# A change to a kernel

A Trainium2 kernel in raw Bass. Each change is traced through the code before it is run; then its result is given, and at the end why.

## The inputs

From the reference program:

~~~python
D_MODEL = 1024
BATCH = 1
SEQ = 256
DEPTH = 2
N_MIXERS = 2
N_RG_LAYERS = (DEPTH + 1) // 2
N_NSA_LAYERS = DEPTH // 2
RMS_EPS = 1e-6
D_FF = 4 * D_MODEL
D_RNN = D_MODEL
RG_BLOCKS = 4
RG_BLOCK_W = D_RNN // RG_BLOCKS
CONV_W = 4
RG_C = 8.0
N_HEADS = 16
HEAD_DIM = D_MODEL // N_HEADS
N_KV_GROUPS = 4
HEADS_PER_GROUP = N_HEADS // N_KV_GROUPS
CMP_LEN = 32
CMP_STRIDE = 16
CMP_RATIO = CMP_LEN // CMP_STRIDE
SLC_LEN = 64
N_SELECT = 16
WINDOW = 512
Q_BLOCK = 128
Q_COLS = N_HEADS * HEAD_DIM
KV_COLS = N_KV_GROUPS * HEAD_DIM
GATE_COLS = 3 * N_HEADS
NSA_IN_COLS = Q_COLS + 6 * KV_COLS + GATE_COLS
ALIBI_MAX = 8.0
NEG_INF = -1e30
FORCE_BONUS = 1e4
CHUNK = 64
N_A = DEPTH // 2
N_B = DEPTH - N_A
ALPHA = (2.0 * DEPTH) ** 0.25
BETA = (8.0 * DEPTH) ** -0.25
A_HEAD_DIM = 64
A_HEADS = D_MODEL // A_HEAD_DIM
LORA_W = 64
LORA_A = 64
LORA_G = 128
GN_EPS = 64e-5
B_HEAD_DIM = 64
B_HEADS = D_MODEL // (2 * B_HEAD_DIM)
SUBLN_EPS = 1e-5
REL_BUCKETS = 32
REL_MAX_DIST = 128
def setup_inputs(seed=0):
    out = dict(first_inputs(seed))
    for name, value in second_inputs(seed + 1).items():
        if name != "x":
            out[name + "_2"] = value
    return out
def setup_inputs(seed=0):
    import zlib
    import numpy as np
    out = dict(_drawn_inputs(seed))
    spreads = {}
    factors = {'norm_mix': 4.052,
     'norm_final': 2.861,
     'rg_b_a': 8.0,
     'rg_b_x': 8.0,
     'nsa_b_gate': 51.377,
     'nsa_pe_k': 60.474,
     'nsa_pe_v': 39.862,
     'a_w1_2': 5.345,
     'a_w2_2': 5.247,
     'a_a0_2': 6.697,
     'a_lnx_g_2': 16.612,
     'a_lnx_b_2': 44.118,
     'b_lam_2': 3.976,
     'b_subln_g_2': 5.523,
     'norm_ffn': 3.864}
    for name, (base, spread) in spreads.items():
        noise = np.random.default_rng([zlib.crc32(name.encode()), seed]).standard_normal(out[name].shape)
        drawn = base * np.exp(spread * noise) if base else spread * noise
        out[name] = __import__('jax').numpy.asarray(drawn.astype(out[name].dtype))
    for name, factor in factors.items():
        out[name] = (out[name] * factor).astype(out[name].dtype)
    return out
~~~

## The kernel

This version passes the check below. Parts that the changes do not touch are left out, as marked.

~~~python
import math
from contextlib import ExitStack
import concourse.bass as bass
import numpy as np
from concourse import mybir
P = 128
D = 1024
T = 256
NC = D // P
FF = 4 * D
TILE = 4096
RING = 4
RMS_EPS = 1e-6
LN_EPS = 1e-5
GN_EPS = 64e-5
SUBLN_EPS = 1e-5
DEPTH = 2
ALPHA = (2.0 * DEPTH) ** 0.25
LAMBDA_INIT = 0.8 - 0.6 * math.exp(-0.3 * 1)
HEADS = 16
DH = 64
CMP_LEN, CMP_STRIDE = 32, 16
NCMP = T // CMP_STRIDE - 1
CH = 64
NT = T // CH
LEVELS = 6
KAPPA = math.exp(-0.5)
MASKED = 1e30
MLP_TILES = 2 * FF // 512
TILE_ORDER = (
    ["rg_x0", "rg_x1", "rg_y0", "rg_y1", "rg_gates", "rg_o0", "rg_o1"] + ["mlp0"] * MLP_TILES
    + ["nsa_c", "nsa_w1", "nsa_q0", "nsa_q1", "nsa_k", "nsa_v", "nsa_o0", "nsa_o1"] + ["mlp1"] * MLP_TILES
    + ["rw_k0", "rw_k1", "rw_lora", "rw_r0", "rw_r1", "rw_v0", "rw_v1", "rw_o0", "rw_o1"] + ["mlp2"] * MLP_TILES
    + ["da_q0", "da_q1", "da_k0", "da_k1", "da_v0", "da_v1", "da_o0", "da_o1"] + ["mlp3"] * MLP_TILES)
NTILES = len(TILE_ORDER)
TILE_AT = {name: TILE_ORDER.index(name) for name in dict.fromkeys(TILE_ORDER)}
PARAM_COLS = [("norm_mix0", 8), ("norm_mix1", 8), ("norm_ffn0", 8), ("norm_ffn1", 8), ("norm_final", 8),
# ... lines 38 to 41 left out
PARAM_AT, NPARAM = {}, 0
# ... lines 43 to 45 left out
CONST_COLS = [("dist", T), ("cmp_bias", 2 * 2 * 8 * NCMP), ("cmp_valid", 2), ("ident", P), ("mean_d", P),
              ("mean_head", P), ("seg", T), ("gram_mask", 2 * CH), ("inv_mask", LEVELS * CH),
              ("inv_mask0", CH), ("diag", CH), ("flip", P)]
CONST_AT, NCONST = {}, 0
# ... lines 50 to 52 left out
def slope(h):
    return 2.0 ** (-8.0 * (h + 1) / HEADS)
TURN, NTURN = {}, 0
def _turns(name, n):
    global NTURN
    TURN[name] = NTURN
    NTURN += n
# ... lines 60 to 92 left out
    _turns(_n, _w)
def build(nc, weights, params, consts, t5, x_in, out):
    f32 = mybir.dt.float32
    bf16 = mybir.dt.bfloat16
    ALU = mybir.AluOpType
    ACT = mybir.ActivationFunctionType
    AX = mybir.AxisListType
    ctx = ExitStack()
    with ctx:
        def sb(name, shape, dt=f32):
            return ctx.enter_context(nc.sbuf_tensor(name, shape, dt))
        ring = sb("ring", [P, RING, TILE])
        x = sb("x", [P, NC, T])
        h = sb("h", [P, NC, T])
        work = sb("work", [P, 14, NC * T])
        par = sb("par", [P, NPARAM])
        con = sb("con", [P, NCONST])
        stat = sb("stat", [P, 1, T])
        small = sb("small", [P, 640])
        zeros = sb("zeros", [P, P], bf16)
        psum = ctx.enter_context(nc.psum_tensor("psum", [P, 8, 512], f32))
        tv_dram = nc.dram_tensor("t5_bias", [8, 384], f32, kind="Internal").ap()
        up_relu = work[:, 1, 0:1024].rearrange("p (m t) -> p m t", m=4)
        up_sq = work[:, 1, 1024:2048].rearrange("p (m t) -> p m t", m=4)
        RG_Y, RG_XC, RG_R, RG_I, RG_A, RG_U, RG_HY = 3, 4, 5, 6, 7, 8, 9
        rg_xp = work[:, 10:12, :].rearrange("p a f -> p (a f)")[:, 0:NC * (T + 3)].rearrange("p (c t) -> p c t", c=NC)
        NSA_Q, NSA_O = 2, 10
        nsa_k = work[:, 3, 0:1024].rearrange("p (b c t) -> p b c t", b=2, c=2)
# ... lines 121 to 132 left out
        SM_MAX, SM_SUM, SM_FAC = 448, 464, 480
        SM_CMAX, SM_CSUM, SM_NLAM, SM_GSUB = 496, 528, 560, 562
        SM_LAM, SM_SP = 564, 568
        RW_K, RW_B, RW_SIG, RW_LC, RW_G, RW_R, RW_V, RW_KK, RW_P, RW_TMP = 2, 3, 4, 5, 6, 7, 8, 9, 12, 13
        RW_T1, RW_LM, RW_X, RW_VT, RW_BT, RW_KT = 2, 3, 4, 5, 7, 9
        RW_YO, RW_TMP2, RW_RSTD = 2, 3, 12
        def units(i):
            return work[:, i, :].rearrange("p (c n t) -> p c n t", c=NC, n=NT)
# ... lines 141 to 149 left out
        DA_Q, DA_K, DA_O, DA_SQ, DA_RSTD = 2, 3, 9, 10, 11
# ... lines 151 to 158 left out
        def sig(name):
            if name not in sems:
                sems[name] = ctx.enter_context(nc.semaphore(name))
            return sems[name]
        slot_full = [sig(f"slot_full{i}") for i in range(RING)]
        tile_used = sig("tile_used")
        bank_filled = sig("bank_filled")
        bank_taken = [sig(f"bank_taken{i}") for i in range(8)]
        params_in = sig("params_in")
# ... lines 168 to 170 left out
        def col(name, i=0, n=1):
            at, w = PARAM_AT[name]
            return par[:, at + i:at + i + n]
        def cst(name, parts=slice(0, P)):
            at, w = CONST_AT[name]
            return con[parts, at:at + w]
        def buf(i, n=1):
            return work[:, i:i + n, :].rearrange("p a f -> p (a f)")
        def chunks(i):
            return work[:, i, :].rearrange("p (c t) -> p c t", c=NC)
        def view(ap, pattern):
            return bass.AP(ap.tensor, ap.offset, [list(ap.ap[0])] + [list(d) for d in pattern])
        def bank(q, n=512):
            return psum[:, q % 8, 0:n]
        def bank2(q, a=2):
            return psum[:, q % 8, :].rearrange("p (a t) -> p a t", a=a)
        def read_out(eng, q):
            eng.wait_ge(bank_taken[q % 8], q // 8 + 1)
        def half(i):
            return slice(64 * i, 64 * i + 64)
        class Count:
            def __init__(self, eng):
                self.eng, self.n, self.last = eng, {}, None
            def done(self, ins, name):
                self.n[name] = self.n.get(name, 0) + 1
                self.last = name
                ins.then_inc(sig(name), 1)
            def taken(self, ins, q):
                self.last = f"bank_taken{q % 8}"
                self.n[self.last] = q // 8 + 1
                ins.then_inc(bank_taken[q % 8], 1)
            def settle(self):
                self.eng.wait_ge(sig(self.last), self.n[self.last])
        block = ctx.enter_context(nc.Block())
        @block.sync
        def _(sp):
            sp.dma_start(x[:, :, :], x_in).then_inc(x_loaded, 16)
            sp.dma_start(par[:, :], params).then_inc(params_in, 16)
            sp.dma_start(con[:, :], consts).then_inc(sig("consts_in"), 16)
            sp.dma_start(t5_onehot, t5).then_inc(sig("t5_in"), 16)
            for n in range(RING):
                sp.dma_start(ring[:, n, :], weights[n, :, :]).then_inc(slot_full[n], 16)
            with sp.Fori(1, NTILES // RING) as turn:
                for n in range(RING):
                    sp.wait_ge(tile_used, (turn - 1) * RING + (n + 1))
                    sp.dma_start(ring[:, n, :], weights[turn * RING + n, :, :]).then_inc(slot_full[n], 16)
            sp.wait_ge(sig("out_ready"), 1)
            sp.dma_start(out, h[:, :, :]).then_inc(sig("out_stored"), 16)
            sp.wait_ge(sig("out_stored"), 16)
        @block.tensor
        def _(pe):
            mm = nc.tensor.matmul
            def open_bank(q):
                if q >= 8:
                    pe.wait_ge(bank_taken[q % 8], q // 8)
            def tile_in(n):
                pe.wait_ge(slot_full[n % RING], 16 * (n // RING + 1))
                return ring[:, n % RING, :]
            def norm_mean(q, src, ready=None, count=0):
                if ready:
                    pe.wait_ge(sig(ready), count)
                open_bank(q)
                for c in range(NC):
                    last = mm(bank(q, T), cst("mean_d"), src[:, c, :], start=(c == 0), stop=(c == NC - 1))
                last.then_inc(bank_filled, 1)
            def project(name, q, src, ready=None, count=0):
                if ready:
                    pe.wait_ge(sig(ready), count)
                n = TILE_AT[name]
                w = tile_in(n)
                for m in range(4):
                    if m % 2 == 0:
                        open_bank(q + m // 2)
                    for k in range(NC):
                        last = mm(bank2(q + m // 2)[:, m % 2, :], w[:, k * 512 + m * P:k * 512 + m * P + P],
                                  src[:, k, :], start=(k == 0), stop=(k == NC - 1))
                    if m == 1:
                        last.then_inc(bank_filled, 1)
                last.then_inc(tile_used, 1)
                add_nothing(bank(q + 1)[:, T:T + 1]).then_inc(bank_filled, 1)
            def add_nothing(column):
                return mm(column, zeros[:, 0:P], zeros[:, 0:1], start=False, stop=True,
                          skip_group_check=True)
            def project_tokens(name, q, src):
                w = tile_in(TILE_AT[name])
                for th in range(2):
                    open_bank(q + th)
                    for k in range(NC):
                        last = mm(bank(q + th), src[:, k, th * P:th * P + P], w[:, k * 512:k * 512 + 512],
                                  start=(k == 0), stop=(k == NC - 1))
                    if th == 0:
                        last.then_inc(bank_filled, 1)
                last.then_inc(tile_used, 1)
                add_nothing(bank(q + 1)[:, 0:1]).then_inc(bank_filled, 1)
            def mlp(layer, src):
                n0 = TILE_AT[f"mlp{layer}"]
                up0 = 32 * layer
                for b in range(4):
                    mm(psum[:, b, :], zeros[:, :], view(zeros[:, 0:1], [[0, 512]]), start=True, stop=True)
                with pe.Fori(0, MLP_TILES // 4) as i:
                    for j in range(4):
                        n = n0 + j
                        pe.wait_ge(slot_full[n % RING], (i + (n // RING + 1)) * 16)
                        w = ring[:, n % RING, :]
                        if j % 2 == 0:
                            for m in range(4):
                                for k in range(NC):
                                    last = mm(psum[:, 4 + m, 0:T], w[:, k * 512 + m * P:k * 512 + m * P + P],
                                              src[:, k, :], start=(k == 0), stop=(k == NC - 1))
                                if m < 3:
                                    last.then_inc(sig("up_filled"), 1)
                            last.then_inc(tile_used, 1)
                            add_nothing(psum[:, 7, 0:1]).then_inc(sig("up_filled"), 1)
                        else:
                            for m in range(4):
                                pe.wait_ge(sig("up_squared"), i * 8 + (up0 + 4 * (j // 2) + m + 1))
                                for o in range(NC):
                                    last = mm(psum[:, o // 2, (o % 2) * T:(o % 2) * T + T],
                                              w[:, m * D + o * P:m * D + o * P + P], up_sq[:, m, :],
                                              start=False, stop=True, skip_group_check=True)
                            last.then_inc(tile_used, 1)
                add_nothing(psum[:, 3, 0:1]).then_inc(sig("mlp_summed"), 1)
            pe.wait_ge(params_in, 16)
            pe.wait_ge(sig("consts_in"), 16)
            pe.wait_ge(sig("t5_in"), 16)
            pe.wait_ge(sig("zeroed"), 1)
            mm(psum[0:8, TURN["tv"] % 8, 0:384], col("rel_bias", 0, 8)[0:32, :], t5_onehot,
               start=True, stop=True).then_inc(bank_filled, 1)
            norm_mean(TURN["rms0"], chunks(0), "norm_sq", 1)
            project("rg_x0", TURN["rg_x"], h, "normed", 1)
# ... lines 301 to 303 left out
            w = tile_in(TILE_AT["rg_gates"])
# ... lines 305 to 313 left out
                                      start=(k == 0), stop=(k == 1))
                    if (blk, g) != (3, 1):
                        last.then_inc(bank_filled, 1)
            last.then_inc(tile_used, 1)
            add_nothing(bank(q)[:, T:T + 1]).then_inc(bank_filled, 1)
            project("rg_o0", TURN["rg_o"], chunks(RG_HY), "rg_hy", 2)
            project("rg_o1", TURN["rg_o"] + 2, chunks(RG_HY))
            norm_mean(TURN["rms1"], chunks(0), "norm_sq", 2)
            pe.wait_ge(sig("normed"), 2)
            mlp(0, h)
            q = TURN["lam"]
            open_bank(q)
            pe.wait_ge(sig("lam_prod"), 1)
            mm(bank(q, 2), cst("mean_d", slice(0, 64)), small[0:64, SM_LAM:SM_LAM + 2],
               start=True, stop=True).then_inc(bank_filled, 1)
            norm_mean(TURN["rms2"], chunks(0), "norm_sq", 3)
            project("nsa_c", TURN["c_in"], h, "normed", 3)
            w = tile_in(TILE_AT["nsa_w1"])
# ... lines 332 to 337 left out
                        last = mm(psum[half(hf), q % 8, kv * 32:kv * 32 + 2 * NCMP],
                                  w[half(hf), (kv * CMP_LEN + l) * DH:(kv * CMP_LEN + l + 1) * DH],
                                  c_blocks[half(hf), kv, l, :], start=(l == 0), stop=(l == CMP_LEN - 1))
            last.then_inc(tile_used, 1)
            add_nothing(bank(q)[:, 32:33]).then_inc(bank_filled, 1)
            q = TURN["gate"]
            open_bank(q)
# ... lines 345 to 390 left out
            def nsa_scores(u):
                j, hf = u // 2, u % 2
                c = j // 4
                for th in range(2):
                    q = TURN[("score", u)] + th
                    open_bank(q)
                    for br in range(2):
                        last = mm(bank(q)[:, br * T:br * T + P * (th + 1)],
                                  chunks(NSA_Q)[half(hf), j, th * P:th * P + P],
                                  nsa_k[half(hf), br, c, 0:P * (th + 1)], start=True, stop=True)
                    last.then_inc(bank_filled, 1)
            def nsa_transposes(u):
                pe.wait_ge(sig("probs_scaled"), 2 * u + 2)
                for br in range(2):
                    q = TURN[("pT", u)] + br
                    open_bank(q)
                    for at, th, kb in ((0, 0, 0), (1, 1, 0), (2, 1, 1)):
                        last = nc.tensor.transpose(bank(q)[:, at * P:at * P + P],
                                                   nsa_s[:, u % 2, th, br, kb * P:kb * P + P], cst("ident"))
                    last.then_inc(bank_filled, 1)
# ... lines 411 to 439 left out
            project("nsa_o0", TURN["nsa_o"], chunks(NSA_O))
            project("nsa_o1", TURN["nsa_o"] + 2, chunks(NSA_O))
            norm_mean(TURN["rms3"], chunks(0), "norm_sq", 4)
            pe.wait_ge(sig("normed"), 4)
            mlp(1, h)
            norm_mean(TURN["rms4"], chunks(0), "norm_sq", 5)
            def lora_up(q, w, at, n, out_rows, src, ready):
                pe.wait_ge(sig("mixed"), ready)
                open_bank(q)
                for k in range(NC):
                    last = mm(psum[out_rows, q % 8, 0:T], w[:, at + k * n:at + k * n + n], src[:, k, :],
                              start=(k == 0), stop=(k == NC - 1))
                last.then_inc(bank_filled, 1)
            def lora_down(q0, w, at, rows, hid, hid_turn, last_of_tile=False):
# ... lines 454 to 460 left out
                    if m % 2 and (last_of_tile is False or m < NC - 1):
                        last.then_inc(bank_filled, 1)
                if last_of_tile:
                    last.then_inc(tile_used, 1)
                    add_nothing(bank(q)[:, T:T + 1]).then_inc(bank_filled, 1)
            def head_sums(q0, src, ready=None, counts=None):
                for i in range(4):
                    q = q0 + i
                    if ready:
                        pe.wait_ge(sig(ready), counts[i])
                    open_bank(q)
                    mm(bank(q), cst("mean_head"), src[:, i * 512:i * 512 + 512],
                       start=True, stop=True).then_inc(bank_filled, 1)
            def per_unit(q, c0, fn, width):
                open_bank(q)
                for c in range(c0, c0 + 512 // (NT * width)):
                    for tc in range(NT):
                        for hf in range(2):
                            at = ((c - c0) * NT + tc) * width
                            lhsT, rhs = fn(half(hf), c, tc)
                            last = mm(psum[half(hf), q % 8, at:at + width], lhsT, rhs, start=True, stop=True)
                last.then_inc(bank_filled, 1)
# ... lines 483 to 485 left out
            w = tile_in(TILE_AT["rw_lora"])
# ... lines 487 to 498 left out
            def swap(src):
                return lambda hf, c, tc: (src[hf, c, tc * CH:tc * CH + CH], cst("diag")[hf, :])
# ... lines 501 to 544 left out
                def heads(q, terms):
                    open_bank(q)
                    for c in range(NC):
                        for i, term in enumerate(terms):
                            for hf in range(2):
                                lhsT, rhs = term(half(hf), c)
                                last = mm(psum[half(hf), q % 8, c * CH:c * CH + CH], lhsT, rhs,
                                          start=(i == 0), stop=(i == len(terms) - 1))
                    last.then_inc(bank_filled, 1)
# ... lines 554 to 569 left out
            def layer_norm(q, n):
                norm_mean(q, x)
                norm_mean(q + 1, chunks(0), "norm_sq", 5 + n)
            read_out(pe, TURN["rw_o"] + 3)
            layer_norm(TURN["ln0"], 1)
            pe.wait_ge(sig("normed"), 6)
            mlp(2, x)
            pe.wait_ge(sig("mlp_added"), 3)
            layer_norm(TURN["ln1"], 2)
            project("da_q0", TURN["da_q"], x, "normed", 7)
# ... lines 580 to 592 left out
            for u in range(10):
# ... lines 594 to 609 left out
                if u >= 2:
# ... lines 611 to 616 left out
                    mm(bank(q)[:, P:T], v1, da_pT[:, u % 2, T:T + P],
                       start=False, stop=True).then_inc(bank_filled, 1)
            for i in range(4):
                q = TURN["subln"] + i
                pe.wait_ge(sig("da_sq"), i + 1)
                open_bank(q)
                mm(bank(q), cst("mean_d"), buf(DA_SQ)[:, i * 512:i * 512 + 512],
                   start=True, stop=True).then_inc(bank_filled, 1)
            project("da_o0", TURN["da_o"], chunks(DA_O), "da_out", 4)
            project("da_o1", TURN["da_o"] + 2, chunks(DA_O))
            read_out(pe, TURN["da_o"] + 3)
            layer_norm(TURN["ln2"], 3)
            pe.wait_ge(sig("normed"), 8)
            mlp(3, x)
            pe.wait_ge(sig("mlp_added"), 4)
            layer_norm(TURN["ln3"], 4)
        @block.scalar
        def _(act):
            own = Count(act)
            done, settle = own.done, own.settle
            A = nc.scalar.activation
            def filled(q):
                act.wait_ge(bank_filled, q + 1)
            def taken(ins, q):
                own.taken(ins, q)
            def square_norm():
                done(A(chunks(0), x[:, :, :], ACT.Square), "norm_sq")
            def root_norm(n):
                act.wait_ge(sig("norm_recip"), n)
                done(A(stat[:, 0, 0:T], stat[:, 0, 0:T], ACT.Sqrt), "norm_rstd")
            def mlp(layer):
                with act.Fori(0, MLP_TILES // 4) as i:
                    for m in range(8):
                        act.wait_ge(sig("up_filled"), i * 8 + (32 * layer + m + 1))
                        A(up_relu[:, m % 4, :], psum[:, 4 + m % 4, 0:T], ACT.Relu).then_inc(sig("up_relu"), 1)
            q = TURN["tv"]
            filled(q)
            taken(A(tv_rows[0:8, :], psum[0:8, q % 8, 0:384], ACT.Copy), q)
            act.wait_ge(x_loaded, 16)
            square_norm()
            act.wait_ge(sig("sp_abs"), 1)
            done(A(small[:, SM_SP:SM_SP + 8], small[:, SM_SP:SM_SP + 8], ACT.Exp, scale=-1.0), "sp_exp")
            root_norm(1)
            act.wait_ge(sig("conv_padded"), 1)
            for i in range(4):
                q = TURN["rg_x"] + i
# ... lines 663 to 684 left out
            for i in range(2):
                act.wait_ge(sig("rg_sq"), i + 1)
                u = buf(RG_U)[:, i * 1024:i * 1024 + 1024]
                done(A(u, u, ACT.Sqrt), "rg_root")
            read_out(act, TURN["rg_o"] + 3)
            square_norm()
            root_norm(2)
            mlp(0)
            q = TURN["lam"]
            filled(q)
            taken(A(small[:, SM_LAM:SM_LAM + 2], bank(q, 2), ACT.Exp, scale=float(D)), q)
            act.wait_ge(sig("mlp_added"), 1)
            square_norm()
            root_norm(3)
# ... lines 699 to 727 left out
            for u in range(17):
# ... lines 729 to 737 left out
                if u >= 1:
                    v = u - 1
                    if v >= 2:
                        if v % 2 == 0:
                            act.wait_ge(sig("pv_half"), (v - 2) // 2 + 1)
                        else:
                            filled(TURN[("pv", (v - 2) // 2)])
# ... lines 745 to 748 left out
            read_out(act, TURN["nsa_o"] + 3)
            square_norm()
            root_norm(4)
            mlp(1)
            act.wait_ge(sig("mlp_added"), 2)
            square_norm()
            root_norm(5)
# ... lines 756 to 825 left out
            for i in range(4):
                s = slice(i * 512, i * 512 + 512)
                act.wait_ge(sig("gn_recip"), i + 1)
                done(A(buf(RW_RSTD)[:, s], buf(RW_RSTD)[:, s], ACT.Sqrt), "gn_rstd")
            def layer_norm(n):
                read_out(act, TURN[f"ln{n - 1}"])
                square_norm()
                root_norm(5 + n)
            layer_norm(1)
            mlp(2)
            layer_norm(2)
            for i in range(4):
                q = TURN["da_q"] + i
# ... lines 839 to 872 left out
            for i in range(4):
                s = slice(i * 512, i * 512 + 512)
                act.wait_ge(sig("da_recip"), i + 1)
                done(A(buf(DA_RSTD)[:, s], buf(DA_RSTD)[:, s], ACT.Sqrt), "da_rstd")
            layer_norm(3)
            mlp(3)
            layer_norm(4)
        @block.vector
        def _(dve):
            own = Count(dve)
            done, settle, taken = own.done, own.settle, own.taken
            V = nc.vector
            def filled(q):
                dve.wait_ge(bank_filled, q + 1)
            def step(ins):
                done(ins, "vector_step")
            def recip_norm(q, eps):
                filled(q)
                taken(V.tensor_scalar(stat[:, 0, 0:T], bank(q, T), eps, None, ALU.add), q)
                settle()
                done(V.reciprocal(stat[:, 0, 0:T], stat[:, 0, 0:T]), "norm_recip")
            def rms_norm(q, n, g, dst):
                recip_norm(q, RMS_EPS)
                dve.wait_ge(sig("norm_rstd"), n)
                for c in range(NC):
                    ins = V.scalar_tensor_tensor(dst[:, c, :], x[:, c, :], col(g, c), stat[:, 0, 0:T],
                                                 ALU.mult, ALU.mult)
                done(ins, "normed")
            def layer_norm(q, n, last=False):
                filled(q)
                taken(V.tensor_tensor(x[:, :, :], x[:, :, :], view(bank(q, T), [[0, NC], [1, T]]),
                                      ALU.subtract), q)
                recip_norm(q + 1, LN_EPS)
                dve.wait_ge(sig("norm_rstd"), 5 + n)
                for c in range(NC):
                    step(V.scalar_tensor_tensor(x[:, c, :], x[:, c, :], col("ln_g", (n - 1) * 8 + c),
                                                stat[:, 0, 0:T], ALU.mult, ALU.mult))
                settle()
                for c in range(NC):
                    ins = V.tensor_scalar((h if last else x)[:, c, :], x[:, c, :], col("ln_b", (n - 1) * 8 + c),
                                          None, ALU.add)
                done(ins, "out_ready" if last else "normed")
            def residual(name, scale=None):
                for i in range(4):
                    q = TURN[name] + i
                    filled(q)
                    xs = x[:, 2 * i:2 * i + 2, :]
                    if scale is None:
                        taken(V.tensor_tensor(xs, xs, bank2(q), ALU.add), q)
                    else:
                        taken(V.scalar_tensor_tensor(xs, xs, scale, bank2(q), ALU.mult, ALU.add), q)
            def mlp(layer, scale=None):
                with dve.Fori(0, MLP_TILES // 4) as i:
                    for m in range(8):
                        dve.wait_ge(sig("up_relu"), i * 8 + (32 * layer + m + 1))
                        V.tensor_tensor(up_sq[:, m % 4, :], up_relu[:, m % 4, :], up_relu[:, m % 4, :],
                                        ALU.mult).then_inc(sig("up_squared"), 1)
                dve.wait_ge(sig("mlp_summed"), layer + 1)
                for b in range(4):
                    xs, acc = x[:, 2 * b:2 * b + 2, :], psum[:, b, :].rearrange("p (a t) -> p a t", a=2)
                    if scale is None:
                        ins = V.tensor_tensor(xs, xs, acc, ALU.add)
                    else:
                        ins = V.scalar_tensor_tensor(xs, xs, scale, acc, ALU.mult, ALU.add)
                done(ins, "mlp_added")
            done(V.memset(zeros[:, :], 0.0), "zeroed")
            done(V.memset(rg_xp[:, :, 0:3], 0.0), "conv_padded")
            dve.wait_ge(params_in, 16)
            dve.wait_ge(x_loaded, 16)
            sp, sp8, nsp8 = (small[:, SM_SP + 8 * i:SM_SP + 8 * i + 8] for i in range(3))
            s1, s2, s3, s4 = (small[:, SM_SP + 24 + 8 * i:SM_SP + 32 + 8 * i] for i in range(4))
# ... lines 944 to 1001 left out
                done(V.tensor_tensor(buf(RG_HY)[:, s], buf(RG_HY)[:, s], buf(RG_Y)[:, s], ALU.mult), "rg_hy")
            residual("rg_o")
            rms_norm(TURN["rms1"], 2, "norm_ffn0", h)
            mlp(0)
            lam = view(col("da_lam"), [[2, 2]])[0:64, :]
            done(V.tensor_tensor(small[0:64, SM_LAM:SM_LAM + 2], lam, view(col("da_lam", 1), [[2, 2]])[0:64, :],
                                 ALU.mult), "lam_prod")
# ... lines 1009 to 1109 left out
            def mix(i, dst):
                for c in range(NC):
                    ins = V.scalar_tensor_tensor(chunks(dst)[:, c, :], h[:, c, :], col("mu", 8 * i + c), x[:, c, :],
                                                 ALU.mult, ALU.add)
                done(ins, "mixed")
# ... lines 1115 to 1155 left out
            def split(i):
                return work[:, i, :].rearrange("p (u t) -> p u t", t=CH)
# ... lines 1158 to 1313 left out
        def _(pool):
            read_out(pool, TURN["tv"])
            pool.dma_start(tv_dram, tv_rows[0:8, :]).then_inc(sig("tv_stored"), 16)
            pool.wait_ge(sig("tv_stored"), 16)
            for u in range(16):
                pool.wait_ge(sig("factors"), u + 1)
                for th in range(2):
                    nk = P * (th + 1)
                    at = SM_FAC + (u % 2) * 4 + th * 2
                    s = nsa_s[:, u % 2, th, :, 0:nk]
                    nc.gpsimd.tensor_tensor(s, s, view(small[:, at:at + 2], [[1, 2], [0, nk]]),
                                            ALU.mult).then_inc(sig("probs_scaled"), 1)
            gb_u = work[:, 0:2, :].rearrange("p a f -> p (a f)").rearrange("p (u a t) -> p u a t", a=2, t=CH)
            lm = work[:, RW_LM, :].rearrange("p (u t) -> p u t", t=CH)
            pool.wait_ge(sig("inv_start"), 2)
            pool.wait_ge(bank_filled, TURN["kt"] + 4)
            for l in range(1, LEVELS):
                if l > 1:
                    pool.wait_ge(bank_filled, TURN[("inv_t", l - 1)] + 4)
                m = cst("inv_mask")[:, l * CH:l * CH + CH]
                nc.gpsimd.tensor_tensor(lm, gb_u[:, :, 0, :], view(m, [[0, 32], [1, CH]]),
                                        ALU.mult).then_inc(sig("inv_masked"), 1)
            read_out(pool, TURN["rw_o"] + 3)
            for at, off, n in ((0, P, P), (P, 0, T)):
                src = bass.AP(tv_dram.tensor, off, [[1, P], [384, 8], [1, n]])
                pool.dma_start(da_flipped[:, :, at:at + n], src).then_inc(sig("bias_in"), 16)
def _tiles(w):
    return [w[:, i * 512:i * 512 + 512].reshape(8, P, 512).transpose(1, 0, 2).reshape(P, TILE)
            for i in range(w.shape[1] // 512)]
def _down(w):
    return [w[i * 512:i * 512 + 512].reshape(4, P, D).transpose(1, 0, 2).reshape(P, TILE)
            for i in range(w.shape[0] // 512)]
def _mlp(up, down):
    return [t for pair in zip(_tiles(up), _down(down)) for t in pair]
def _cols(v):
    return np.asarray(v).reshape(-1, P).T
def _pad(a, w):
    out = np.zeros((P, w), np.float32)
    out[:a.shape[0], :a.shape[1]] = a
    return out
def _head_order():
    return [(2 * (j // 4) + hf) * 4 + j % 4 for j in range(8) for hf in range(2)]
# ... lines 1356 to 1436 left out
def kernel(**inputs):
# ... lines 1438 to 1444 left out
    args = {name: nc.dram_tensor(name, a.shape, mybir.dt.float32, kind="ExternalInput").ap()
            for name, a in arrays.items()}
    out = nc.dram_tensor("out", (P, NC, T), mybir.dt.float32, kind="ExternalOutput").ap()
# ... lines 1448 to 1451 left out
~~~

## The check

Each version is built for the chip and then run in the instruction-level simulator with its race detector on. The run must end, and the outputs must be finite and agree with the reference within bounds. A version can fail by a data race, a semaphore race, a deadlock, NaN or inf, wrong values, a read of memory that it has not written, or a refusal by the build. The simulator fills memory that was never written with NaN and refuses most reads of bytes that still belong to an earlier tile. The race detector takes semaphore waits and drains, with what follows from them, as order. Queue order serves between TensorE's matmuls and transposes, except in the row-tile case below; on another engine it does not order a compute instruction's write after an earlier compute instruction's read, whatever the distance. It also counts as data races, when nothing orders them, two engines on one PSUM bank and 32-partition quadrant, reads included; two matmuls from different row tiles of one tiling mode into one bank and quadrant; and two Pool instructions in which different Q7 cores both read or both write the same 16 partitions, the cores being counted from each operand's start partition. A wait on an engine's compute instruction covers its earlier compute instructions. Most reads of SBUF or PSUM bytes last written under another tensor's name are refused, padding included.

## Change 1, to the kernel above

~~~diff
--- before.py
+++ after.py
@@ -26,7 +26,9 @@
 LEVELS = 6
 KAPPA = math.exp(-0.5)
 MASKED = 1e30
-MLP_TILES = 2 * FF // 512
+FBLOCKS = FF // 512
+MLP_TILES = 2 * FBLOCKS
+NORMED_AT = (2, 4, 6, 8)
 TILE_ORDER = (
     ["rg_x0", "rg_x1", "rg_y0", "rg_y1", "rg_gates", "rg_o0", "rg_o1"] + ["mlp0"] * MLP_TILES
     + ["nsa_c", "nsa_w1", "nsa_q0", "nsa_q1", "nsa_k", "nsa_v", "nsa_o0", "nsa_o1"] + ["mlp1"] * MLP_TILES
@@ -93,6 +95,7 @@
     _turns(_n, _w)
 def build(nc, weights, params, consts, t5, x_in, out):
     f32 = mybir.dt.float32
+    f32r = mybir.dt.float32r
     bf16 = mybir.dt.bfloat16
     ALU = mybir.AluOpType
     ACT = mybir.ActivationFunctionType
@@ -104,16 +107,22 @@
         ring = sb("ring", [P, RING, TILE])
         x = sb("x", [P, NC, T])
         h = sb("h", [P, NC, T])
+        work_at = (nc.sbuf_base + 31) // 32 * 32
         work = sb("work", [P, 14, NC * T])
         par = sb("par", [P, NPARAM])
         con = sb("con", [P, NCONST])
         stat = sb("stat", [P, 1, T])
         small = sb("small", [P, 640])
         zeros = sb("zeros", [P, P], bf16)
+        def over(name, i, shape):
+            return nc.alloc_sbuf_tensor_at(name, shape, f32r, offset=work_at + 4 * NC * T * i)
         psum = ctx.enter_context(nc.psum_tensor("psum", [P, 8, 512], f32))
         tv_dram = nc.dram_tensor("t5_bias", [8, 384], f32, kind="Internal").ap()
         up_relu = work[:, 1, 0:1024].rearrange("p (m t) -> p m t", m=4)
         up_sq = work[:, 1, 1024:2048].rearrange("p (m t) -> p m t", m=4)
+        act_split = over("act_split", 2, [P, 2, NC, T])
+        up_split = over("up_split", 4, [P, 2, 4, T])
+        w_split = over("w_split", 6, [P, 2, 2, TILE])
         RG_Y, RG_XC, RG_R, RG_I, RG_A, RG_U, RG_HY = 3, 4, 5, 6, 7, 8, 9
         rg_xp = work[:, 10:12, :].rearrange("p a f -> p (a f)")[:, 0:NC * (T + 3)].rearrange("p (c t) -> p c t", c=NC)
         NSA_Q, NSA_O = 2, 10
@@ -161,7 +170,7 @@
                 sems[name] = ctx.enter_context(nc.semaphore(name))
             return sems[name]
         slot_full = [sig(f"slot_full{i}") for i in range(RING)]
-        tile_used = sig("tile_used")
+        slot_used = [sig(f"slot_used{i}") for i in range(RING)]
         bank_filled = sig("bank_filled")
         bank_taken = [sig(f"bank_taken{i}") for i in range(8)]
         params_in = sig("params_in")
@@ -212,7 +221,7 @@
                 sp.dma_start(ring[:, n, :], weights[n, :, :]).then_inc(slot_full[n], 16)
             with sp.Fori(1, NTILES // RING) as turn:
                 for n in range(RING):
-                    sp.wait_ge(tile_used, (turn - 1) * RING + (n + 1))
+                    sp.wait_ge(slot_used[n], turn * 1)
                     sp.dma_start(ring[:, n, :], weights[turn * RING + n, :, :]).then_inc(slot_full[n], 16)
             sp.wait_ge(sig("out_ready"), 1)
             sp.dma_start(out, h[:, :, :]).then_inc(sig("out_stored"), 16)
@@ -246,13 +255,14 @@
                                   src[:, k, :], start=(k == 0), stop=(k == NC - 1))
                     if m == 1:
                         last.then_inc(bank_filled, 1)
-                last.then_inc(tile_used, 1)
+                last.then_inc(slot_used[n % RING], 1)
                 add_nothing(bank(q + 1)[:, T:T + 1]).then_inc(bank_filled, 1)
             def add_nothing(column):
                 return mm(column, zeros[:, 0:P], zeros[:, 0:1], start=False, stop=True,
                           skip_group_check=True)
             def project_tokens(name, q, src):
-                w = tile_in(TILE_AT[name])
+                n = TILE_AT[name]
+                w = tile_in(n)
                 for th in range(2):
                     open_bank(q + th)
                     for k in range(NC):
@@ -260,36 +270,35 @@
                                   start=(k == 0), stop=(k == NC - 1))
                     if th == 0:
                         last.then_inc(bank_filled, 1)
-                last.then_inc(tile_used, 1)
+                last.then_inc(slot_used[n % RING], 1)
                 add_nothing(bank(q + 1)[:, 0:1]).then_inc(bank_filled, 1)
-            def mlp(layer, src):
-                n0 = TILE_AT[f"mlp{layer}"]
-                up0 = 32 * layer
+            def product(out, w, at, rhs, m, start, stop, **kw):
+                for i, (a, b) in enumerate(((0, 0), (0, 1), (1, 0))):
+                    last = mm(out, w[:, a, at:at + P], rhs[:, b, m, :], start=start and i == 0,
+                              stop=stop and i == 2, **kw)
+                return last
+            def mlp(layer, q):
+                read_out(pe, q)
+                splits0 = 64 * layer
                 for b in range(4):
-                    mm(psum[:, b, :], zeros[:, :], view(zeros[:, 0:1], [[0, 512]]), start=True, stop=True)
-                with pe.Fori(0, MLP_TILES // 4) as i:
-                    for j in range(4):
-                        n = n0 + j
-                        pe.wait_ge(slot_full[n % RING], (i + (n // RING + 1)) * 16)
-                        w = ring[:, n % RING, :]
-                        if j % 2 == 0:
-                            for m in range(4):
-                                for k in range(NC):
-                                    last = mm(psum[:, 4 + m, 0:T], w[:, k * 512 + m * P:k * 512 + m * P + P],
-                                              src[:, k, :], start=(k == 0), stop=(k == NC - 1))
-                                if m < 3:
-                                    last.then_inc(sig("up_filled"), 1)
-                            last.then_inc(tile_used, 1)
-                            add_nothing(psum[:, 7, 0:1]).then_inc(sig("up_filled"), 1)
-                        else:
-                            for m in range(4):
-                                pe.wait_ge(sig("up_squared"), i * 8 + (up0 + 4 * (j // 2) + m + 1))
-                                for o in range(NC):
-                                    last = mm(psum[:, o // 2, (o % 2) * T:(o % 2) * T + T],
-                                              w[:, m * D + o * P:m * D + o * P + P], up_sq[:, m, :],
-                                              start=False, stop=True, skip_group_check=True)
-                            last.then_inc(tile_used, 1)
-                add_nothing(psum[:, 3, 0:1]).then_inc(sig("mlp_summed"), 1)
+                    last = mm(psum[:, b, :], zeros[:, :], view(zeros[:, 0:1], [[0, 512]]), start=True, stop=True)
+                last.then_inc(sig("down_done"), 1)
+                with pe.Fori(0, FBLOCKS) as i:
+                    for m in range(4):
+                        for k in range(NC):
+                            if m == 0 and k % 2 == 0:
+                                pe.wait_ge(sig("weights_split"), i * 8 + (splits0 + k // 2 + 1))
+                                pe.wait_ge(sig("acts_split"), 4 * layer + k // 2 + 1)
+                            last = product(psum[:, 4 + m, 0:T], w_split[:, 0, :, :], k * 512 + m * P, act_split, k,
+                                           k == 0, k == NC - 1)
+                        last.then_inc(sig("up_filled"), 1)
+                    for m in range(4):
+                        pe.wait_ge(sig("weights_split"), i * 8 + (splits0 + 4 + m + 1))
+                        pe.wait_ge(sig("up_split"), i * 4 + (32 * layer + m + 1))
+                        for o in range(NC):
+                            last = product(psum[:, o // 2, (o % 2) * T:(o % 2) * T + T], w_split[:, 1, :, :],
+                                           m * D + o * P, up_split, m, False, True, skip_group_check=True)
+                    last.then_inc(sig("down_done"), 1)
             pe.wait_ge(params_in, 16)
             pe.wait_ge(sig("consts_in"), 16)
             pe.wait_ge(sig("t5_in"), 16)
@@ -314,13 +323,12 @@
                                       start=(k == 0), stop=(k == 1))
                     if (blk, g) != (3, 1):
                         last.then_inc(bank_filled, 1)
-            last.then_inc(tile_used, 1)
+            last.then_inc(slot_used[TILE_AT["rg_gates"] % RING], 1)
             add_nothing(bank(q)[:, T:T + 1]).then_inc(bank_filled, 1)
             project("rg_o0", TURN["rg_o"], chunks(RG_HY), "rg_hy", 2)
             project("rg_o1", TURN["rg_o"] + 2, chunks(RG_HY))
             norm_mean(TURN["rms1"], chunks(0), "norm_sq", 2)
-            pe.wait_ge(sig("normed"), 2)
-            mlp(0, h)
+            mlp(0, TURN["rms1"])
             q = TURN["lam"]
             open_bank(q)
             pe.wait_ge(sig("lam_prod"), 1)
@@ -338,7 +346,7 @@
                         last = mm(psum[half(hf), q % 8, kv * 32:kv * 32 + 2 * NCMP],
                                   w[half(hf), (kv * CMP_LEN + l) * DH:(kv * CMP_LEN + l + 1) * DH],
                                   c_blocks[half(hf), kv, l, :], start=(l == 0), stop=(l == CMP_LEN - 1))
-            last.then_inc(tile_used, 1)
+            last.then_inc(slot_used[TILE_AT["nsa_w1"] % RING], 1)
             add_nothing(bank(q)[:, 32:33]).then_inc(bank_filled, 1)
             q = TURN["gate"]
             open_bank(q)
@@ -440,8 +448,7 @@
             project("nsa_o0", TURN["nsa_o"], chunks(NSA_O))
             project("nsa_o1", TURN["nsa_o"] + 2, chunks(NSA_O))
             norm_mean(TURN["rms3"], chunks(0), "norm_sq", 4)
-            pe.wait_ge(sig("normed"), 4)
-            mlp(1, h)
+            mlp(1, TURN["rms3"])
             norm_mean(TURN["rms4"], chunks(0), "norm_sq", 5)
             def lora_up(q, w, at, n, out_rows, src, ready):
                 pe.wait_ge(sig("mixed"), ready)
@@ -461,7 +468,7 @@
                     if m % 2 and (last_of_tile is False or m < NC - 1):
                         last.then_inc(bank_filled, 1)
                 if last_of_tile:
-                    last.then_inc(tile_used, 1)
+                    last.then_inc(slot_used[TILE_AT["rw_lora"] % RING], 1)
                     add_nothing(bank(q)[:, T:T + 1]).then_inc(bank_filled, 1)
             def head_sums(q0, src, ready=None, counts=None):
                 for i in range(4):
@@ -572,8 +579,7 @@
                 norm_mean(q + 1, chunks(0), "norm_sq", 5 + n)
             read_out(pe, TURN["rw_o"] + 3)
             layer_norm(TURN["ln0"], 1)
-            pe.wait_ge(sig("normed"), 6)
-            mlp(2, x)
+            mlp(2, TURN["ln0"] + 1)
             pe.wait_ge(sig("mlp_added"), 3)
             layer_norm(TURN["ln1"], 2)
             project("da_q0", TURN["da_q"], x, "normed", 7)
@@ -626,8 +632,7 @@
             project("da_o1", TURN["da_o"] + 2, chunks(DA_O))
             read_out(pe, TURN["da_o"] + 3)
             layer_norm(TURN["ln2"], 3)
-            pe.wait_ge(sig("normed"), 8)
-            mlp(3, x)
+            mlp(3, TURN["ln2"] + 1)
             pe.wait_ge(sig("mlp_added"), 4)
             layer_norm(TURN["ln3"], 4)
         @block.scalar
@@ -644,11 +649,32 @@
             def root_norm(n):
                 act.wait_ge(sig("norm_recip"), n)
                 done(A(stat[:, 0, 0:T], stat[:, 0, 0:T], ACT.Sqrt), "norm_rstd")
-            def mlp(layer):
-                with act.Fori(0, MLP_TILES // 4) as i:
-                    for m in range(8):
-                        act.wait_ge(sig("up_filled"), i * 8 + (32 * layer + m + 1))
-                        A(up_relu[:, m % 4, :], psum[:, 4 + m % 4, 0:T], ACT.Relu).then_inc(sig("up_relu"), 1)
+            def split_acts(layer, src):
+                act.wait_ge(sig("normed"), NORMED_AT[layer])
+                for k in range(4):
+                    done(A(act_split[:, 0, 2 * k:2 * k + 2, :], src[:, 2 * k:2 * k + 2, :], ACT.Copy), "acts_high")
+            def mlp(layer, src):
+                n0 = TILE_AT[f"mlp{layer}"]
+                def split(i, j, quarter):
+                    n = n0 + j
+                    if quarter == 0:
+                        act.wait_ge(slot_full[n % RING], (i + (n // RING + 1)) * 16)
+                    f = slice(1024 * quarter, 1024 * quarter + 1024)
+                    A(w_split[:, j % 2, 0, f], ring[:, n % RING, f], ACT.Copy).then_inc(sig("weights_high"), 1)
+                split_acts(layer, src)
+                with act.Fori(0, FBLOCKS // 2) as i:
+                    for b in range(2):
+                        for quarter in range(4):
+                            split(i, 2 * b, quarter)
+                        for m in range(4):
+                            if m == 0:
+                                act.wait_ge(sig("down_done"), i * 2 + ((FBLOCKS + 1) * layer + b + 1))
+                            split(i, 2 * b + 1, m)
+                            at = i * 8 + (32 * layer + 4 * b + m + 1)
+                            act.wait_ge(sig("up_filled"), at)
+                            A(up_relu[:, m, :], psum[:, 4 + m, 0:T], ACT.Relu).then_inc(sig("up_relu"), 1)
+                            act.wait_ge(sig("up_squared"), at)
+                            A(up_split[:, 0, m, :], up_sq[:, m, :], ACT.Copy).then_inc(sig("up_high"), 1)
             q = TURN["tv"]
             filled(q)
             taken(A(tv_rows[0:8, :], psum[0:8, q % 8, 0:384], ACT.Copy), q)
@@ -689,7 +715,8 @@
             read_out(act, TURN["rg_o"] + 3)
             square_norm()
             root_norm(2)
-            mlp(0)
+            act.wait_ge(sig("tv_stored"), 16)
+            mlp(0, h)
             q = TURN["lam"]
             filled(q)
             taken(A(small[:, SM_LAM:SM_LAM + 2], bank(q, 2), ACT.Exp, scale=float(D)), q)
@@ -749,7 +776,7 @@
             read_out(act, TURN["nsa_o"] + 3)
             square_norm()
             root_norm(4)
-            mlp(1)
+            mlp(1, h)
             act.wait_ge(sig("mlp_added"), 2)
             square_norm()
             root_norm(5)
@@ -832,7 +859,7 @@
                 square_norm()
                 root_norm(5 + n)
             layer_norm(1)
-            mlp(2)
+            mlp(2, x)
             layer_norm(2)
             for i in range(4):
                 q = TURN["da_q"] + i
@@ -875,7 +902,7 @@
                 act.wait_ge(sig("da_recip"), i + 1)
                 done(A(buf(DA_RSTD)[:, s], buf(DA_RSTD)[:, s], ACT.Sqrt), "da_rstd")
             layer_norm(3)
-            mlp(3)
+            mlp(3, x)
             layer_norm(4)
         @block.vector
         def _(dve):
@@ -922,12 +949,36 @@
                     else:
                         taken(V.scalar_tensor_tensor(xs, xs, scale, bank2(q), ALU.mult, ALU.add), q)
             def mlp(layer, scale=None):
-                with dve.Fori(0, MLP_TILES // 4) as i:
-                    for m in range(8):
-                        dve.wait_ge(sig("up_relu"), i * 8 + (32 * layer + m + 1))
-                        V.tensor_tensor(up_sq[:, m % 4, :], up_relu[:, m % 4, :], up_relu[:, m % 4, :],
-                                        ALU.mult).then_inc(sig("up_squared"), 1)
-                dve.wait_ge(sig("mlp_summed"), layer + 1)
+                n0 = TILE_AT[f"mlp{layer}"]
+                src = h if scale is None else x
+                def split(i, j, quarter):
+                    n = n0 + j
+                    dve.wait_ge(sig("weights_high"), i * 16 + (64 * layer + 4 * j + quarter + 1))
+                    f = slice(1024 * quarter, 1024 * quarter + 1024)
+                    V.tensor_tensor(w_split[:, j % 2, 1, f], ring[:, n % RING, f],
+                                    w_split[:, j % 2, 0, f].bitcast(f32),
+                                    ALU.subtract).then_inc(sig("weights_split"), 1)
+                    if quarter == 3:
+                        V.memset(small[:, 639:640], 0.0).then_inc(slot_used[n % RING], 1)
+                for k in range(4):
+                    dve.wait_ge(sig("acts_high"), 4 * layer + k + 1)
+                    done(V.tensor_tensor(act_split[:, 1, 2 * k:2 * k + 2, :], src[:, 2 * k:2 * k + 2, :],
+                                         act_split[:, 0, 2 * k:2 * k + 2, :].bitcast(f32), ALU.subtract),
+                         "acts_split")
+                with dve.Fori(0, FBLOCKS // 2) as i:
+                    for b in range(2):
+                        for quarter in range(4):
+                            split(i, 2 * b, quarter)
+                        for m in range(4):
+                            split(i, 2 * b + 1, m)
+                            at = i * 8 + (32 * layer + 4 * b + m + 1)
+                            dve.wait_ge(sig("up_relu"), at)
+                            V.tensor_tensor(up_sq[:, m, :], up_relu[:, m, :], up_relu[:, m, :],
+                                            ALU.mult).then_inc(sig("up_squared"), 1)
+                            dve.wait_ge(sig("up_high"), at)
+                            V.tensor_tensor(up_split[:, 1, m, :], up_sq[:, m, :], up_split[:, 0, m, :].bitcast(f32),
+                                            ALU.subtract).then_inc(sig("up_split"), 1)
+                dve.wait_ge(sig("down_done"), (FBLOCKS + 1) * (layer + 1))
                 for b in range(4):
                     xs, acc = x[:, 2 * b:2 * b + 2, :], psum[:, b, :].rearrange("p (a t) -> p a t", a=2)
                     if scale is None:
@@ -1002,6 +1053,7 @@
                 done(V.tensor_tensor(buf(RG_HY)[:, s], buf(RG_HY)[:, s], buf(RG_Y)[:, s], ALU.mult), "rg_hy")
             residual("rg_o")
             rms_norm(TURN["rms1"], 2, "norm_ffn0", h)
+            dve.wait_ge(sig("tv_stored"), 16)
             mlp(0)
             lam = view(col("da_lam"), [[2, 2]])[0:64, :]
             done(V.tensor_tensor(small[0:64, SM_LAM:SM_LAM + 2], lam, view(col("da_lam", 1), [[2, 2]])[0:64, :],
~~~

### Trace

1. The hunks in order.
- Constants: FBLOCKS = 4096/512 = 8, MLP_TILES = 16, NORMED_AT = (2, 4, 6, 8).
- New f32r tensors over `work`: act_split from slot 2, up_split from slot 4, w_split from slot 6.
- `tile_used` becomes four `slot_used[n]`; the sync loop waits `turn * 1`.
- project, project_tokens, rg_gates, nsa_w1 and lora_down increment their slot's semaphore.
- PE mlp is rewritten: `read_out(pe, q)`, zeroing of banks 0-3, three-term products, `down_done`. The `normed` waits go, as do `mlp_summed` and the add_nothing calls in mlp.
- ACT mlp copies high parts of activations, weights and squares. DVE mlp subtracts for low parts, and a memset of small[639] frees the slot.
- ACT and DVE wait on tv_stored before mlp(0).

2. Ring counts. NTILES = 7+16+8+16+9+16+8+16 = 96, so the loop runs turns 1 to 23. Before loading turn 1 into slot n, one use is needed; before turn 23, 23 uses. Each tile gives one increment. In mlp, the DVE memset after quarter 3 gives it. That memset follows the subtraction that read the ring, and a wait on an engine's compute instruction covers its earlier compute instructions. ACT's ring read precedes the `weights_high` increment DVE waited for. The slot is free at that point.

3. Weight counts. ACT gives 4 quarters for j=0, 4 for j=1, and so on: 16 per trip, 64 per layer (4 trips). DVE waits `i * 16 + (64 * layer + 4 * j + quarter + 1)`: trip 0 gives 1..16, trip 3 of layer 0 gives 49..64. PE waits weights_split at i*8+splits0+1..4 for up and +5..8 for down; i=0 gives 1..8, i=4 gives 33..40, i=7 gives 57..64. These agree with production order. up_split is 4 per block: 1..4 first, 29..32 last.

4. Can a w_split half be overwritten while PE reads it? Up half: the next block's quarter 0 on ACT comes after the wait on up_filled for m=3, which is on PE's last up product. Down half: ACT waits down_done >= i*2+9*layer+b+1. Block 0 needs 1 (zeroing), block 3 needs 4 (three down passes), block 7 needs 8; the layer totals 9, which DVE's final wait `(FBLOCKS + 1) * (layer + 1)` uses. DVE's low writes follow weights_high. Both halves are ordered.

5. Is there a cycle? PE up m=0 needs only up quarters and acts. ACT then splits down quarter m, waits up_filled, writes relu; DVE squares after its own split of quarter m; ACT copies; DVE subtracts; PE down starts. No wait points back.

6. Small buffers. up_relu[m] is rewritten by ACT after it waited up_squared for the earlier block. up_sq[m] is rewritten by DVE after it waited up_high. up_split is rewritten after up_filled of the next block, which lies behind PE's down reads on its queue. The DVE read of up_sq in the subtraction follows up_high, itself behind up_squared, so that same-engine read has a semaphore behind it.

7. PSUM. `read_out(pe, q)` waits for DVE's reading of the norm bank, the last bank used before mlp; DVE's residual reads are earlier. Banks 4-7 are read by ACT before up_split reaches the value PE needs. Each m starts fresh in its own bank, and banks 0-3 accumulate onto zeros whose has_written bits the zeroing matmul set, as the Trainium skill's PSUM page describes for a matmul without first_mm. After the layer, lam_prod or norm_sq follows mlp_added. PSUM is sound.

8. Removed normed waits: PE no longer reads h or x in mlp. ACT waits NORMED_AT, and act_split's quarters reach PE through acts_split 1..4, 5..8, and so on.

9. Extents of the overlays. A slot is 2048 fp32 = 8 KiB. act_split is 2*8*256 = 4096: slots 2 and 3. up_split is 2*4*256 = 2048: all of slot 4. w_split is 2*2*4096 = 16384: slots 6 to 13. Slots 0 and 1 hold the norm squares and up_relu/up_sq. Only slot 5 stays untouched during an MLP.

10. What else lives in `work` during an MLP? For mlp(0), tv_rows is covered by the two tv_stored waits. For mlp(2), Pool runs `read_out(pool, TURN["rw_o"] + 3)` and then two DMAs into `da_flipped[:, :, at:at + n]`, with columns 0..127 and 128..383 for 8 heads: 8*384 = 3072 elements, 12 KiB per partition. These go out once the mixer's output is read, which is before or during mlp(2), for use in the attention after it.

11. Where is da_flipped? Its definition is left out, so placement is tested by size. It is filled from fp32 tv_dram; as fp32 it needs 12 KiB. h and x hold 2048 elements each. con holds 256+480+2+128+128+128+256+128+384+64+64+128 = 2146. small holds 640, stat 256, and the ring is streaming. A separate tensor: ring 64 + x 8 + h 8 + work 112 = 192 KiB, plus con 8.4, small 2.5, stat 1, zeros 0.25 gives about 204 KiB before par, leaving no 12 KiB under about 208. par is not a place for it either, since its parameters are still read. So it lies in `work`, and any contiguous 3072 elements in slots 2-13 touch slot 4 or slot 6 or beyond, since slot 5 alone has 2048. Slots 0-1 were busy in the passing code too.

12. Is that overlap ordered? Pool's DMAs wait only on rw_o+3's bank_taken. ACT's writes to act_split and w_split in layer 2 wait on normed 6, slot_full, down_done and up_filled. DVE's wait on weights_high and the like. None derives from bias_in, and ACT's and DVE's mlp have no wait on it. Pool waits for nothing in mlp(2). The DMA write and the ACT or DVE writes to the same bytes are therefore unordered on every schedule. In the earlier code mlp(2) used slot 1 only, which kept them apart.

13. Consequence beyond the race: if the DMA lands first, the split values replace the bias table, and the later read would meet bytes written under w_split's or act_split's name. That read comes after the write conflict, so it is second.

14. Ranking: ring, split, PSUM and count paths all hold. The unordered da_flipped DMA against the new overlays in mlp(2) is met first and does not depend on timing. Residual doubt is the unseen placement and dtype of da_flipped. The forecast is a data race.

Verdict before the run: it fails with a data race (chance of passing: 10 in 100).

### Result

The version failed with a data race.

~~~text
RaceCondition: Single-core race (core 0)
WRITE(w_split_51) without proper synchronization with prior op WRITE(work) that updates bias_in to 16, but this WRITE only waited on bias_in >= 0. The prior op is SDMA packets on SWDGE queue 0 (qPoolDynamic) engines 0,1,2,3,4,5,6,7,8,9,10,11,12,13,14,15 (#1 on engine 0).
Prior Instruction I-7848 :  PL DMACopy wait:S[bank_taken7]>=34 out=[dt.float32@work_set+18432:[[28672, 128], [384, 8], [1, 128]]] in=[dt.float32@t5_bias_set+128:[[1, 128], [384, 8], [1, 128]]] queue=qPoolDynamic mode=Copy oob_is_err=True cce_op=AluOpType.bypass single_packet=False ant_dge_precooked=False  update:S[bias_in]+=16
Current Instruction I-5723 : ACT Activation wait:S[slot_full1]>=R[Activation_tmp_5710] out=[dt.float32r@w_split_51_set+8192:[[16384, 128], [1, 1024]]] in=[dt.float32@ring_set+4096:[[16384, 128], [1, 1024]], 0, 1, 0] func=ActivationFunctionType.Copy  update:S[weights_high]++1
~~~

## Trying a fix

Step 12 found it: Pool's DMA, waiting only `bank_taken7` >= 34, writes `work` at 18432 (slot 9), while ACT's `w_split_51` write at 8192 starts in slot 10, with `bias_in` >= 0. Pool must start after mlp(2)'s last overlay access; `mlp_added` 3 marks that.

~~~diff
--- before.py
+++ after.py
@@ -1386,5 +1386,5 @@
                 nc.gpsimd.tensor_tensor(lm, gb_u[:, :, 0, :], view(m, [[0, 32], [1, CH]]),
                                         ALU.mult).then_inc(sig("inv_masked"), 1)
-            read_out(pool, TURN["rw_o"] + 3)
+            pool.wait_ge(sig("mlp_added"), 3)
             for at, off, n in ((0, P, P), (P, 0, T)):
                 src = bass.AP(tv_dram.tensor, off, [[1, P], [384, 8], [1, n]])
~~~

DVE raises `mlp_added` to 3 after `down_done` 27, so PE's reads and the ACT and DVE writes of the overlays precede both DMAs; the old bank wait is implied through PE's `read_out`. No printed wait for `bias_in` stands before that count, so a cycle is unlikely. The remaining risk lies in left-out attention lines: a buffer set up before mlp(2), or padding last written under `w_split`, which the race could have hidden. Chance of passing: 80 in 100.

The patched version passed the check.

The run confirms the cause and the placement of the wait; it passed in the simulator and was not run on a chip. The patch cures the fault: both bias DMAs now follow every access to the overlays in mlp(2), and the split products stay whole. It gives up any overlap of the bias DMAs with that MLP. No other printed place needs the same mending. DVE's call of `mlp(2)`, on which the count of 3 rests, and the attention lines named as a risk are left out above; PE's printed wait for `mlp_added` 3 after its own `mlp(2)` agrees with that count.

## Why change 1 failed

The rule is the check's: between engines, only semaphore waits and drains, with what follows from them, order accesses. The Trainium skill's page "Trainium Architecture — The Big Picture" also calls unsynchronised access to the same memory by parallel engines a real hazard. Before the change, the MLP touched only slot 1 of `work`, and that alone protected the bias table. A chip could corrupt weights or bias (not run).

The trace in hindsight. Step 12 decided it: no wait links Pool's DMA with mlp(2)'s new overlays. Step 11 is false where it says "any contiguous 3072 elements in slots 2-13 touch slot 4 or slot 6 or beyond": slots 2 and 3 hold 4096 elements, so 3072 fit there. They would meet `act_split`, so the conclusion stands. Step 9 is also false where it says that only slot 5 stays untouched during an MLP: slot 0 holds the norm squares, and the MLP code does not access it either; nothing rests on this. Step 11 inferred the placement of `da_flipped` from sizes, since its definition is left out; the message settles it at element 18432, the start of slot 9, in float32; its 3072 elements reach into slot 10, all under `w_split`. Step 13's second fault, a later read of replaced bias bytes, was not seen in a run; in the patched version the DMA follows mlp(2), so it is absent.

To carry over. When a change lays new scratch over a shared buffer during a phase, list every access that another queue may make to the same bytes in that phase, DMA prefetches included, and check that waits order it before the scratch's first access or after its last one. A prefetch whose data is read after the phase must come after the last one.
